# A change to a kernel

A Trainium2 kernel in Tile. Each change is traced through the code before it is run; then its result is given, and at the end why.

## The inputs

From the reference program:

~~~python
D_MODEL = 1024
BATCH = 1
SEQ = 512
DEPTH = 1
N_MEM = 256
GRID_W = 64
HY_W = 512
NA_HEADS = 8
NA_HEAD_DIM = 64
NA_W = NA_HEADS * NA_HEAD_DIM
NA_WIN_ROWS = 8
NA_WIN_COLS = 16
SC_W = 512
XA_HEADS = 4
XA_HEAD_DIM = D_MODEL // XA_HEADS
D_FF = 2816
HY_ORDER = 2
HY_EMB = 33
HY_HIDDEN = 64
HY_FAST_DECAY = 0.3
HY_SLOW_DECAY = 1.5
HY_TARGET = 1e-2
N_BRANCH = 3
EPS = 1e-6
PROJ_W = 3 * HY_W + 3 * NA_W + 3 * SC_W + N_BRANCH * D_MODEL
kernel_name = "hybrid_hyena_natten_shortconv_encoder"
_drawn_inputs = setup_inputs
def setup_inputs(seed: int = 0) -> dict:
    key = jax.random.key(seed)
    ks = jax.random.split(key, 24)
    def nrm(k, shape, scale):
        return jax.random.normal(k, shape, jnp.float32) * scale
    return {
        "x": nrm(ks[0], (BATCH, SEQ, D_MODEL), 1.0),
        "mem": nrm(ks[1], (BATCH, N_MEM, D_MODEL), 1.0),
        "norm_gains": 1.0 + nrm(ks[2], (DEPTH, 6, D_MODEL), 0.05),
        "mem_norm": 1.0 + nrm(ks[3], (DEPTH, D_MODEL), 0.05),
        "w_in": nrm(ks[4], (DEPTH, D_MODEL, PROJ_W), D_MODEL ** -0.5),
        "gate_bias": nrm(ks[5], (DEPTH, N_BRANCH, D_MODEL), 0.02),
        "hy_short_w": nrm(ks[6], (DEPTH, 3, 3 * HY_W), 3 ** -0.5),
        "hy_w1": nrm(ks[7], (DEPTH, HY_EMB, HY_HIDDEN), HY_EMB ** -0.5),
        "hy_b1": nrm(ks[8], (DEPTH, HY_HIDDEN), 0.02),
        "hy_w2": nrm(ks[9], (DEPTH, HY_HIDDEN, HY_HIDDEN), HY_HIDDEN ** -0.5),
        "hy_b2": nrm(ks[10], (DEPTH, HY_HIDDEN), 0.02),
        "hy_w3": nrm(ks[11], (DEPTH, HY_HIDDEN, 2 * HY_ORDER * HY_W), 0.05 * HY_HIDDEN ** -0.5),
        "hy_freq": 1.0 + nrm(ks[12], (DEPTH, 2, HY_HIDDEN), 0.05),
        "hy_bias": nrm(ks[13], (DEPTH, HY_ORDER, HY_W), 0.1),
        "na_rpb": nrm(ks[14], (DEPTH, NA_HEADS, 2 * NA_WIN_ROWS - 1, 2 * NA_WIN_COLS - 1), 0.02),
        "sc_conv_w": nrm(ks[15], (DEPTH, 3, SC_W), 3 ** -0.5),
        "w_branch": nrm(ks[16], (DEPTH, N_BRANCH, HY_W, D_MODEL), HY_W ** -0.5),
        "w_out": nrm(ks[17], (DEPTH, D_MODEL, D_MODEL), D_MODEL ** -0.5),
        "xa_wq": nrm(ks[18], (DEPTH, D_MODEL, D_MODEL), D_MODEL ** -0.5),
        "xa_wkv": nrm(ks[19], (DEPTH, D_MODEL, 2 * D_MODEL), D_MODEL ** -0.5),
        "xa_wo": nrm(ks[20], (DEPTH, D_MODEL, D_MODEL), D_MODEL ** -0.5),
        "ffn_up": nrm(ks[21], (DEPTH, D_MODEL, 2 * D_FF), D_MODEL ** -0.5),
        "ffn_conv": nrm(ks[22], (DEPTH, 3, 2 * D_FF), 3 ** -0.5),
        "ffn_down": nrm(ks[23], (DEPTH, D_FF, D_MODEL), D_FF ** -0.5),
    }
def setup_inputs(seed=0):
    import zlib
    import numpy as np
    out = dict(_drawn_inputs(seed))
    spreads = {}
    factors = {'gate_bias': 8.0, 'hy_b1': 8.0, 'hy_b2': 8.0, 'hy_freq': 8.0, 'na_rpb': 26.761}
    for name, (base, spread) in spreads.items():
        noise = np.random.default_rng([zlib.crc32(name.encode()), seed]).standard_normal(out[name].shape)
        drawn = base * np.exp(spread * noise) if base else spread * noise
        out[name] = __import__('jax').numpy.asarray(drawn.astype(out[name].dtype))
    for name, factor in factors.items():
        out[name] = (out[name] * factor).astype(out[name].dtype)
    return out
~~~

## The kernel

This version passes the check below. Parts that the changes do not touch are left out, as marked.

~~~python
from contextlib import ExitStack
from itertools import islice
import concourse.bass as bass
from concourse import mybir
F32 = mybir.dt.float32
F32R = mybir.dt.float32r
ACT = mybir.ActivationFunctionType
ALU = mybir.AluOpType
AX = mybir.AxisListType
PSUM = bass.MemoryType.PSUM
P = 128
L = 512
D = 1024
M = 256
KD = D // P
CH = 512
# ... lines 17 to 20 left out
GM = 0
GB = GM + 8
HYW = GB + 24
# ... lines 24 to 26 left out
def f(ap):
    return ap.bitcast(F32)
# ... lines 29 to 35 left out
class Trunk:
    def __init__(self, ctx, tc, d, dump=None):
# ... lines 38 to 40 left out
        self.base = ctx.enter_context(tc.tile_pool(name="base", bufs=1))
        self.dram = ctx.enter_context(tc.tile_pool(name="scratch", bufs=1, space=bass.MemoryType.DRAM))
        self.psum = ctx.enter_context(tc.tile_pool(name="psum", bufs=1, space=PSUM))
    def pool(self, name, **kw):
        return self.tc.tile_pool(name=name, bufs=1, reuse_waits="tile", **kw)
    def mm_bank(self):
        return self.psum.tile([P, 512], F32, tag="mm", bufs=4, name="mm")
    def aux_bank(self):
        return self.psum.tile([P, 512], F32, tag="aux", bufs=4, name="aux")
    def tmp(self, tag, shape=(P, 512), bufs=2, dtype=F32):
        return self.little.tile(list(shape), dtype, tag=tag, bufs=bufs, name=tag)
    def high(self, out, in_, scale=1.0):
        self.nc.scalar.activation(out=out, in_=in_, func=ACT.Copy, bias=0.0, scale=scale)
    def low(self, out, in_, high, eng=None):
        (eng or self.nc.vector).tensor_tensor(out=out, in0=in_, in1=f(high), op=ALU.subtract)
    def split(self, out_h, out_l, in_, eng=None):
        self.high(out_h, in_)
        self.low(out_l, in_, out_h, eng)
    def mm3(self, out, a, b, first, last):
        (ah, al), (bh, bl) = a, b
        mm = self.nc.tensor.matmul
        mm(out, ah, bh, start=first, stop=False)
        mm(out, ah, bl, start=False, stop=False)
        mm(out, al, bh, start=False, stop=last)
    def block(self, src):
        h = self.base.tile([P, 1024], F32R, tag="wh", bufs=4, name="wh")
        lo = self.base.tile([P, 1024], F32R, tag="wl", bufs=4, name="wl")
        self.load_split(h[:], lo[:], src)
        return h, lo
    def block_parts(self, src):
        raw, h, lo = (self.base.tile([P, 1024], t, tag=tag, bufs=n, name=tag) for tag, t, n in
# ... lines 72 to 76 left out
    def load_raw(self, src):
        raw = self.base.tile([P, 1024], F32, tag="wr", bufs=3, name="wr")
        self.nc.sync.dma_start(out=raw[:], in_=src)
        return raw
    def load_split(self, h, lo, src, eng=None):
        self.split(h, lo, self.load_raw(src)[:], eng)
    def colvec(self, c):
        return self.cols[:, c : c + 1]
    WARM = 10
    def first_constants(self):
        nc, b = self.nc, self.little
        self.ones = b.tile([P, P], F32, name="ones")
        nc.vector.memset(self.ones[:], 1.0)
        ps = self.aux_bank()
        for i in range(self.WARM):
            nc.tensor.matmul(ps[:, :P], self.ones[:], self.ones[:], start=i == 0, stop=i == self.WARM - 1)
        self.gain0 = b.tile([P, KD], F32, name="gain0")
        nc.sync.dma_start(out=self.gain0[:], in_=self.d["gain0"])
    def constants(self):
        nc, b, d = self.nc, self.little, self.d
        self.cols = b.tile([P, NCOL], F32, name="cols")
        nc.sync.dma_start(out=self.cols[:], in_=d["cols"])
        self.ident = b.tile([P, P], F32, name="ident")
        nc.sync.dma_start(out=self.ident[:], in_=d["ident"])
        self.eps = b.tile([P, 33], F32, name="eps")
        nc.vector.memset(self.eps[:, 0:1], EPS)
# ... lines 103 to 113 left out
    def token_squares(self, tot, n):
        ps = self.aux_bank()
        nt, last = n // P, len(tot) - 1
        for j in range(nt):
            for i, t in enumerate(tot):
                self.nc.tensor.matmul(ps[:, j : j + 1], t[:, j * P : (j + 1) * P], self.ones[:, 0:1],
                                      start=j == i == 0, stop=j == nt - 1 and i == last)
        return ps
    def token_rstd(self, pool, ssq, n):
        nc = self.nc
        nt = n // P
        r = self.rstd(ssq[:, :nt], nt)
        bc = self.aux_bank()
        dg = pool.tile([P, nt, P], F32, name="diag")
        nc.vector.tensor_tensor(out=dg[:], in0=shaped(self.ident[:], 0, [0, nt], [1, P]), in1=shaped(r, 0, [1, nt], [0, P]),
                                op=ALU.mult)
        nc.tensor.matmul(bc[:, :n], self.ones[:], dg[:].rearrange("p a b -> p (a b)"), start=True, stop=True)
        return bc, r
    def load_feature(self, pool, src, n, k):
        raw = pool.tile([P, n], F32, tag="nc_raw", bufs=KD, name="nc_raw")
        self.nc.sync.dma_start(out=raw[:], in_=src[:, k, :])
        return raw
    def squares(self, pool, raw, n, tot, square, add):
        sq = pool.tile([P, n], F32, tag="nc_sq", bufs=4, name="nc_sq")
        if square is self.nc.scalar:
            square.activation(out=sq[:], in_=raw[:], func=ACT.Square)
        else:
            square.tensor_tensor(out=sq[:], in0=raw[:], in1=raw[:], op=ALU.mult)
        if tot is not None:
            add.tensor_tensor(out=sq[:], in0=sq[:], in1=tot[:], op=ALU.add)
        return sq
    def normed(self, pool, keep, raw, bc, n, gcol, name):
        t = pool.tile([P, n], F32, tag="nc_sq", bufs=4, name="nc_t")
        self.nc.vector.scalar_tensor_tensor(out=t[:], in0=raw[:], scalar=self.colvec(gcol), in1=bc, op0=ALU.mult, op1=ALU.mult)
        h = keep.tile([P, n], F32R, tag=name + "h", bufs=KD, name=name + "h")
        lo = keep.tile([P, n], F32R, tag=name + "l", bufs=KD, name=name + "l")
        self.split(h[:], lo[:], t[:])
        return h, lo
    def norm_columns(self, pool, src, n, gcol, name, keep, out):
        raws, tot = [], None
        for k in range(KD):
# ... lines 155 to 202 stand in the diff
        for k in range(KD):
            c = slice(k * P, (k + 1) * P)
# ... lines 205 to 215 stand in the diff
        nc.scalar.activation(out=out, in_=ps, func=ACT.Copy, bias=0.0, scale=self.colvec(w1))
        nc.vector.scalar_tensor_tensor(
# ... lines 218 to 225 stand in the diff
            )
    def sine(self, pool, ps, rows, bcol, fcol):
        nc, v = self.nc, self.nc.vector
        a, t, n = (pool.tile([P, CH], F32, tag=tag, bufs=b, name=tag)[:rows, :] for tag, b in (("hfa", 2), ("hfb", 2), ("dec", 2)))
        sm = self.small
        v.tensor_scalar(out=a, in0=ps, scalar1=sm[:rows, bcol : bcol + 1], scalar2=sm[:rows, fcol : fcol + 1],
                        op0=ALU.add, op1=ALU.mult)
        magic = 12582912.0
        v.tensor_scalar(out=t, in0=a, scalar1=0.15915494309189535, scalar2=magic, op0=ALU.mult, op1=ALU.add)
        v.tensor_scalar(out=n, in0=t, scalar1=-magic, scalar2=None, op0=ALU.add)
        for c in (6.28125, 0.0019353071795864769):
            v.scalar_tensor_tensor(out=a, in0=n, scalar=-c, in1=a, op0=ALU.mult, op1=ALU.add)
# ... lines 238 to 260 stand in the diff
        self.low(hs[64:, :], h2[64:, :], hs[64:, :])
        yield hs
    def filter_mats(self, pool):
        nc, d = self.nc, self.d
        mats = {}
        for n in ("cos", "sin"):
            h, lo = (pool.tile([P, 1024], F32R, name=n + s) for s in "hl")
            for c in self.HALVES:
                raw = pool.tile([P, CH], F32, tag="kt", bufs=4, name="raw")
                nc.sync.dma_start(out=raw[:], in_=d["hy_" + n][:, c])
                self.split(h[:, c], lo[:, c], raw[:], nc.gpsimd)
            mats[n] = tuple(q[:].rearrange("p (a b) -> p a b", a=4) for q in (h, lo))
        self.kd = self.dram.tile([2, 2, P, 8, 256], F32, name="kd")
# ... lines 274 to 290 stand in the diff
            nc.sync.dma_start(out=dec[:], in_=d["decay"][:, t, :])
            part = []
            for i, n in enumerate("ab"):
                ps = self.aux_bank()
                c = slice(i * CH, (i + 1) * CH)
                tt = slice(t * P, (t + 1) * P)
                nc.tensor.matmul(ps[:], hs[:, tt], w3a[:, c], start=True, stop=False)
                nc.tensor.matmul(ps[:], hs[:, tt], w3b[:, c], start=False, stop=True)
                e = pool.tile([P, CH], F32, tag="hf" + n, bufs=2, name="hf")
                nc.vector.tensor_tensor(out=e[:], in0=ps[:], in1=dec[:], op=ALU.mult)
                part.append(e)
            if not t:
                s = part[0][0:1, :]
                nc.vector.tensor_tensor(out=s, in0=s, in1=part[1][0:1, :], op=ALU.add)
                nc.vector.scalar_tensor_tensor(out=s, in0=s, scalar=0.5, in1=bias[:], op0=ALU.mult, op1=ALU.add)
            for n, s in zip("ab", part):
                h = pool.tile([P, CH], F32R, tag="h" + n, bufs=4, name="h" + n)
                lo = pool.tile([P, CH], F32R, tag="l" + n, bufs=4, name="l" + n)
                self.split(h[:], lo[:], s[:])
                ab[n, t] = (h[:], lo[:])
        yield ab
    PLACES = ((0, 1), (6, 3), (4, 5), (2, 7))
    def spectra(self, pool, mats, ab, o):
        nc = self.nc
        half = slice(0, P), slice(P, 2 * P)
        for ri, (n, m) in enumerate((("a", "cos"), ("b", "sin"))):
            def product(tiles, fs):
                ps = self.aux_bank()
                for t in tiles:
                    self.mm3(ps[:], tuple(q[:, t, fs] for q in mats[m]), ab[n, t], t == tiles[0], t == tiles[-1])
                return ps
            four, two = product((0,), half[0]), product((1,), half[0])
            odd = [product((2, 3), half[ft]) for ft in range(2)]
            plus, minus = (pool.tile([P, CH], F32, tag="od", bufs=2, name="od") for _ in range(2))
            self.high(minus[:], two[:])
            nc.vector.tensor_tensor(out=plus[:], in0=four[:], in1=minus[:], op=ALU.add)
            nc.vector.tensor_tensor(out=minus[:], in0=four[:], in1=minus[:], op=ALU.subtract)
            for ft, ev in enumerate((plus, minus)):
                for side in range(2):
                    k = pool.tile([P, CH], F32, tag="kt", bufs=4, name="kt")
                    if not ri:
                        nc.vector.tensor_tensor(out=k[:], in0=ev[:], in1=odd[ft][:], op=ALU.subtract if side else ALU.add)
                    elif not side:
                        nc.vector.scalar_tensor_tensor(out=k[:], in0=odd[ft][:], scalar=-1.0, in1=ev[:], op0=ALU.mult, op1=ALU.subtract)
                    else:
                        nc.vector.tensor_tensor(out=k[:], in0=odd[ft][:], in1=ev[:], op=ALU.subtract)
                    nc.sync.dma_start(out=self.kd[o, :, :, self.PLACES[2 * side + ft][ri], :].rearrange("c p x -> p c x"),
                                      in_=k[:].rearrange("p (a b) -> p a b", a=2))
            yield
    def hyena_consts(self, pool):
        nc, d = self.nc, self.d
        self.waves = {}
        raws = [pool.tile([P, 2048], F32, tag="ab", bufs=2, name="raw") for _ in range(2)]
        for i, n in enumerate(("f", "e", "o")):
            raw = raws[i % 2][:, i // 2 * 1024 : (i // 2 + 1) * 1024]
            nc.sync.dma_start(out=raw, in_=d["hy_" + n])
# ... lines 347 to 354 stand in the diff
    def conv_in(self, pool, v):
        nc = self.nc
        sh, sl = (pool.tile([P, 4, 256], F32R, tag="s" + q, bufs=1, name="s" + q) for q in "hl")
        for i in range(2):
            tr = self.aux_bank()
            for r in range(4):
                nc.tensor.transpose(tr[:, r * P : (r + 1) * P], shaped(v[i][:], r, [4, P]), self.ident[:])
            cs = slice(i * P, (i + 1) * P)
            t3 = tr[:].rearrange("p (a b) -> p a b", a=4)
            self.split(sh[:, :, cs], sl[:, :, cs], t3)
        return sh, sl
    def conv_forward(self, pool, c, o, folded):
        nc, v = self.nc, self.nc.vector
        sh, sl = folded
        k = pool.tile([P, 8, 256], F32, tag="kst", bufs=1, name="kst")
        for i in range(2):
            nc.sync.dma_start(out=k[:, 4 * i : 4 * i + 4], in_=self.kd[o, c, :, 4 * i : 4 * i + 4])
        wh, wl = self.waves["f"]
        def sums(r):
            ps = self.aux_bank()
            for cs in range(2):
                w = slice((2 * r + cs) * P, (2 * r + cs + 1) * P)
                self.mm3(ps[:, cs * 256 : (cs + 1) * 256], (wh[:, w], wl[:, w]), (sh[:, r, :], sl[:, r, :]), cs == 0, cs == 1)
            return ps
        even, odd, plus = (pool.tile([P, 1024], F32, tag="fly" + q, bufs=1, name="fly") for q in "eop")
        for out, r in ((even, 0), (odd, 1)):
            low, high = out[:, 0:512], out[:, 512:1024]
# ... lines 382 to 384 left out
            if r:
                high = shaped(out[:], 768, [-256, 2], [1, 256])
# ... lines 387 to 394 left out
        a, b = (pool.tile([P, 2048], F32, tag="ab", bufs=2, name="ab") for _ in range(2))
# ... lines 396 to 402 left out
        for t, op, eng in ((a, ALU.add, v), (b, ALU.subtract, nc.gpsimd)):
            def part(i, step):
                return shaped(t[:], 256 * i, [256 * step, 2], [1, 256])
            eng.tensor_tensor(out=part(0, 4), in0=part(0, 4), in1=part(1, 4), op=op)
            eng.tensor_tensor(out=part(6, -4), in0=part(6, -4), in1=part(3, 4), op=op)
            eng.tensor_tensor(out=part(1, 2), in0=part(0, 6), in1=part(4, -2), op=ALU.add)
            eng.tensor_tensor(out=part(5, 2), in0=part(0, 6), in1=part(4, -2), op=ALU.subtract)
        return a, b
    def conv_split(self, pool, y):
        out = []
        for t, q in zip(y, "cs"):
            h, lo = (self.products.tile([P, 4, 256], F32R, tag="y" + q + s, bufs=1, name="y" + q + s) for s in "hl")
            self.split(h[:], lo[:], shaped(t[:], 256, [512, 4], [1, 256]))
            out.append((h, lo))
        return out
    def conv_back(self, y, gate):
        nc = self.nc
        for i in range(2):
            uw = self.aux_bank()
            for n, q in enumerate("eo"):
                for m in range(4):
                    ft, cs = m // 2, m % 2
                    part, c = 2 * n + ft, slice(i * P, (i + 1) * P)
                    fs = slice(m * 256, (m + 1) * 256)
                    self.mm3(uw[:, n * 256 : (n + 1) * 256], tuple(t[:, part, c] for t in y[cs]), tuple(t[:, fs] for t in self.waves[q]),
                             n == 0 and m == 0, n == 1 and m == 3)
            g = shaped(gate[i][:], 0, [1, 2], [2, 256])
# ... lines 430 to 483 stand in the diff
            if step >= 2:
                h, bp = (step - 2) // 2, step % 2
                if step % 4 == 2:
                    po = self.aux_bank()
                self.na_values(h, bp, turned.pop(step - 2), v, po)
                if step % 4 == 1:
                    hi, lo = (yp.tile([P, L], F32R, tag="yb" + q, bufs=4, name="yb" + q) for q in "hl")
                    src = shaped(po[:], 7 * 16 + 15, [128, 4], [-16, 8], [-1, 16])
                    nat = [[16, 4], [64, 8], [1, 16]]
                    self.high(shaped(hi[:], 0, *nat), src)
                    self.low(shaped(lo[:], 0, *nat), src, shaped(hi[:], 0, *nat))
                    out.append((hi[:], lo[:]))
            if 1 <= step < 17:
                turned[step - 1] = self.na_turn(pool, weights.pop(step - 1), step % 2)
            next(between, None)
# ... lines 499 to 506 stand in the diff
            qa = pool.tile([P, L], F32R, tag="qa", bufs=4, name="qa")
            src = shaped(pq[own, :], 7 * 64 + 15, [16, 4], [-64, 8], [-1, 16])
            self.high(qa[own, :].rearrange("p (b r c) -> p b r c", b=4, r=8), src)
            self.low(qa[oth, :].rearrange("p (b r c) -> p b r c", b=4, r=8), src,
                     qa[own, :].rearrange("p (b r c) -> p b r c", b=4, r=8))
            ka = pool.tile([P, L], F32R, tag="ka", bufs=4, name="ka")
            kb = pool.tile([P, L], F32R, tag="kb", bufs=3, name="kb")
            self.high(ka[own, :], pk[own, :])
            self.low(ka[oth, :], pk[own, :], ka[own, :])
            nc.sync.dma_start(out=f(kb[oth, :]), in_=f(ka[own, :]))
            nc.sync.dma_start(out=f(kb[own, :]), in_=f(ka[oth, :]))
            out.append([qa, ka, kb, None])
        return out
    def na_weights(self, pool, h, bp, head, mask):
        nc, d = self.nc, self.d
        qa, ka, kb, gm = head
        if gm is None:
            g = pool.tile([P, 8, 48], F32, tag="rpb", bufs=1, name="rpb")
            src = bass.AP(d["na_rpb"].tensor, d["na_rpb"].offset + h * 16 * 720, [[48, 8], [720, 16], [1, 384]])
            nc.sync.dma_start(out=g[:].rearrange("p r x -> p (r x)"), in_=src)
            gm = head[3] = []
            for i, x0 in enumerate((16, 8, 0)):
                t = pool.tile([P, 8, 32], F32, tag="gm", bufs=4, name="gm")
                nc.gpsimd.tensor_tensor(out=t[:], in0=g[:, :, x0 : x0 + 32], in1=shaped(mask[:], 32 * i, [0, 8], [1, 32]),
                                        op=ALU.add)
                gm.append(t)
        ps = self.aux_bank()
# ... lines 534 to 554 left out
        pt = pool.tile([P, 512], F32, tag="npt", bufs=2, name="npt")
# ... lines 556 to 567 left out
    def softmax(self, pool, out, s, scale):
        nc = self.nc
        nm, sm, rs = (self.tmp("smx" + q, (P, 2), bufs=4) for q in "msr")
        nc.vector.tensor_reduce(out=nm[:], in_=s[:], axis=AX.X, op=ALU.max, negate=True)
        if scale != 1.0:
            nc.vector.tensor_scalar(out=nm[:], in0=nm[:], scalar1=scale, scalar2=None, op0=ALU.mult)
        for i in range(2):
            nc.scalar.activation(out=out[:, i, :], in_=s[:, i, :], func=ACT.Exp, bias=nm[:, i : i + 1], scale=scale,
                                 accum_out=sm[:, i : i + 1])
        nc.vector.reciprocal(out=rs[:], in_=sm[:])
        for i in range(2):
            nc.vector.tensor_scalar(out=out[:, i, :], in0=out[:, i, :], scalar1=rs[:, i : i + 1], scalar2=1.0,
                                    op0=ALU.mult, op1=ALU.mult)
    def split_tiles(self, pool, name, ys):
        out = []
        for y in ys:
            h, lo = (pool.tile([P, L], F32R, tag=name + q, bufs=4, name=name + q) for q in "hl")
            self.split(h[:], lo[:], y[:])
            out.append((h[:], lo[:]))
# ... lines 587 to 594 stand in the diff
        for k in range(4):
            c = slice(i * 512 + k * P, i * 512 + (k + 1) * P)
            self.mm3(ps[:], (w[0][:, c], w[1][:, c]), y[k], k == 0, k == 3)
        return ps
    BESIDE = 14
    def merge_first(self, pool, dp, x, ya, yc, out):
        nc = self.nc
        gs, gb = [], []
        out.append((gs, gb))
        for i in range(2):
            gs.append(self.gate(pool, 0, 2 * dp + i, x, "gsum", 4))
            yield
        w = self.block(self.d["w_branch"][dp, 0])
# ... lines 608 to 610 left out
        yield
        gc = []
        for i in range(2):
            gc.append(self.gate(pool, 2, 2 * dp + i, x, "gtmp", 2))
            yield
        w = self.block(self.d["w_branch"][dp, 2])
        for i in range(2):
            ps = self.branch(w, i, yc)
            nc.vector.tensor_tensor(out=gc[i][:], in0=ps[:], in1=gc[i][:], op=ALU.mult)
            nc.gpsimd.tensor_tensor(out=gs[i][:], in0=gs[i][:], in1=gc[i][:], op=ALU.add)
# ... lines 621 to 637 left out
    def token_product(self, wres, src, lhs, gain, gain2, ht, between=()):
# ... lines 639 to 648 left out
        late = []
        for j in range(4):
            js = slice(j * P, (j + 1) * P)
            banks = []
# ... lines 653 to 671 left out
    def rstd_sqrt(self, ssq, rest=None):
        nc, v = self.nc, self.nc.vector
        bias = self.eps[:, 0:1]
        if rest is not None:
            e = self.tmp("rste", (P, 1), bufs=4)
            v.tensor_scalar(out=e[:], in0=rest, scalar1=1.0 / D, scalar2=EPS, op0=ALU.mult, op1=ALU.add)
            bias = e[:]
# ... lines 679 to 688 left out
    HALVES = (slice(0, 512), slice(512, 1024))
# ... lines 690 to 710 left out
        h, lo = (t[:, j // 2] for t in ht)
# ... lines 712 to 737 left out
    def memory_values(self, vm, mem, n):
        banks = [self.mm_bank() for _ in range(2)]
        for kp in range(4):
# ... lines 741 to 752 left out
        ps = self.mm_bank()
        self.project_all(ps, w, ht)
        h, lo = (pool.tile([P, L], F32R, tag="qo" + s, bufs=10, name="xq") for s in "hl")
# ... lines 756 to 826 left out
    LATE = 6
    def mlp_down(self, yp, act):
# ... lines 829 to 832 left out
        for n in range(2):
            banks = [self.mm_bank() for _ in range(4)]
            ws = []
# ... lines 836 to 839 left out
            late = self.LATE if n else 0
            for kp in range(KF // 2):
                ws.append(self.block(d["ffn_down"][n, kp]))
                for k in (2 * kp, 2 * kp + 1):
                    if k < KF - late:
                        for j in range(4):
                            one(j, k)
            for j in range(4):
                for k in range(KF - late, KF):
                    one(j, k)
                junk = yp.tile([P, 512], F32, tag="y1", bufs=2, name="y1")
                self.square_sum(acc[j][:, n : n + 1], banks[j][:], junk[:])
                nc.vector.tensor_tensor(out=ys[n][j][:], in0=banks[j][:], in1=gain[:, n * 512 : (n + 1) * 512], op=ALU.mult)
# ... lines 853 to 855 left out
                x = self.xr[j]
                rows = slice(j * P, (j + 1) * P)
                for i, c in enumerate(self.HALVES):
                    nc.vector.scalar_tensor_tensor(out=x[:, c], in0=ys[i][j][:], scalar=r[:, 0:1], in1=x[:, c],
                                                   op0=ALU.mult, op1=ALU.add)
                    nc.sync.dma_start(out=d["out"][rows, c], in_=x[:, c])
    def go(self):
        tc, nc, d = self.tc, self.nc, self.d
        right, left = ExitStack(), ExitStack()
        def on_right(name):
# ... lines 866 to 915 stand in the diff
        fill = beside()
        with self.pool("products") as self.products, self.pool("spectral") as sp:
            self.hyena_consts(sp)
            parts = ((0, 0), (0, 1), (1, 0), (1, 1))
            last = None
            for n, (o, c) in enumerate(parts):
                next(fill)
                y = self.conv_forward(sp, c, o, folded)
                next(fill)
                if last:
                    self.conv_back(*last)
                next(fill)
                if n < 3:
                    o2, c2 = parts[n + 1]
                    folded = self.conv_in(hy, vx[4 * o2 + 2 * c2 : 4 * o2 + 2 * c2 + 2])
                last = self.conv_split(sp, y), vx[4 * o + 4 + 2 * c : 4 * o + 6 + 2 * c]
            next(fill)
            next(fill)
            self.conv_back(*last)
            for _ in fill:
                pass
        yp = on_right("y")
        ya = self.split_tiles(yp, "ya", vx[8:])
        yc = self.split_tiles(yp, "yc", yc)
        left.close()
        gp = on_right("gates")
        with self.pool("natten") as na:
            first = []
# ... lines 944 to 947 left out
        for n, _ in enumerate(gates, self.BESIDE + 1):
# ... lines 949 to 1011 left out
def host(a):
# ... lines 1013 to 1025 left out
    w_in = a["w_in"][0]
# ... lines 1027 to 1056 left out
    dec = np.exp((-t * deltas).astype(np.float64)).astype(f32)[order]
# ... lines 1058 to 1079 left out
    at = np.arange(32)[None, :]
    mask = []
    for b, base in ((0, 0), (1, 8), (3, 32)):
        first = np.clip(16 * b + back - 8, 0, 48) - base
# ... lines 1084 to 1100 left out
~~~

## The check

Each version is built for the chip and then run in the instruction-level simulator with its race detector on. The run must end, and the outputs must be finite and agree with the reference within bounds. A version can fail by a data race, a semaphore race, a deadlock, NaN or inf, wrong values, a read of memory that it has not written, or a refusal by the build. The simulator fills memory that was never written with NaN and refuses most reads of bytes that still belong to an earlier tile. Tile gives a tile its slot at its first write; tiles of one tag take their slots in the order in which the code first writes them, while other ready work may be reordered; a deadlock over slots is found when the kernel is built.

## Change 1, to the kernel above

~~~diff
--- before.py
+++ after.py
@@ -155,48 +155,79 @@
             raws.append(self.load_feature(pool, src, n, k))
             tot = self.squares(pool, raws[k], n, tot, self.nc.scalar, self.nc.vector)
         yield
-        bc, _ = self.token_rstd(pool, self.token_squares([tot], n), n)
+        bc, _ = self.token_rstd(pool, self.token_squares([tot[:]], n), n)
         out += zip(*[self.normed(pool, keep, raws[k], bc[:, :n], n, gcol + k, name) for k in range(KD)])
         yield
-    def open_input(self, pool, keep, ahead):
-        nc = self.nc
-        xh, xl, blocks, raws = [], [], [], []
+    def open_input(self, pn, pf, keep, ahead, small):
+        nc = self.nc
+        eh, el, raws = [], [], []
+        def feature():
+            k = len(raws)
+            raws.append(self.load_feature(pn, self.d["xt"], L, k))
+            g = self.gain0[:, k : k + 1]
+            h = pf.tile([P, L], F32R, tag="h" + "ab"[k // 4], bufs=4, name="eh")
+            lo = pf.tile([P, L], F32R, tag="l" + "ab"[k // 4], bufs=4, name="el")
+            self.high(h[:], raws[k][:], g)
+            nc.vector.scalar_tensor_tensor(out=lo[:], in0=raws[k][:], scalar=g, in1=f(h[:]), op0=ALU.mult, op1=ALU.subtract)
+            eh.append(h)
+            el.append(lo)
+        banks = [self.mm_bank() for _ in range(4)]
+        ws = []
+        def part(b, ks):
+            h, lo = ws[b]
+            for k in ks:
+                c = slice(k * P, (k + 1) * P)
+                self.mm3(banks[b][:], (h[:, c], lo[:, c]), (eh[k][:], el[k][:]), k == 0, k == KD - 1)
         first = self.block_parts(ahead[0])
+        feature()
+        ws.append(next(first))
+        feature()
+        next(first)
+        feature()
+        ws.append(self.block(ahead[1]))
+        feature()
+        ws.append(self.block(ahead[2]))
+        for k in range(4, KD):
+            feature()
+        small()
+        self.constants()
+        ws.append(self.block(ahead[3]))
+        part(0, range(4))
+        part(1, range(4))
+        part(2, range(4))
+        sine = self.filter_net(pf, self.hy)
+        next(sine)
+        for k in range(4, KD):
+            for b in range(3):
+                part(b, (k,))
+        wide = [pf.tile([P, 1024], F32, tag="w3" + n, bufs=1, name="sq") for n in "ab"]
+        sq = [pn.tile([P, L], F32, tag="nc_sq", bufs=4, name="nc_sq")[:] for _ in range(4)] + [t[:, c] for t in wide for c in self.HALVES]
         for k in range(KD):
-            if k < 2:
-                blocks = [next(first)]
-            if k in (2, 5):
-                blocks.append(self.block(ahead[len(blocks)]))
-            raws.append(self.load_feature(pool, self.d["xt"], L, k))
-            if k == 1:
-                self.constants()
-            g = self.gain0[:, k : k + 1]
+            nc.scalar.activation(out=sq[k], in_=raws[k][:], func=ACT.Square)
+        next(sine)
+        ssq = self.token_squares(sq, L)
+        part(3, range(4))
+        bc, r = self.token_rstd(pn, ssq, L)
+        part(3, range(4, KD))
+        self.token_scale = pf.tile([P, P], F32, name="token_scale")
+        nc.vector.tensor_copy(out=self.token_scale[:, 0:4], in_=r)
+        scale = pf.tile([P, L], F32, name="scale")
+        self.high(scale[:], bc[:])
+        def scaled(b):
+            t = self.tap() if b == 3 else pf.tile([P, L], F32, tag="scaled", bufs=3, name="scaled")
+            nc.vector.tensor_tensor(out=t[:], in0=banks[b][:], in1=scale[:], op=ALU.mult)
+            return t
+        def norm(k):
+            t = pn.tile([P, L], F32, tag="nc_sq", bufs=4, name="nc_t")
+            nc.vector.scalar_tensor_tensor(out=t[:], in0=raws[k][:], scalar=self.gain0[:, k : k + 1], in1=scale[:],
+                                           op0=ALU.mult, op1=ALU.mult)
             h = keep.tile([P, L], F32R, tag="xh", bufs=KD, name="xh")
             lo = keep.tile([P, L], F32R, tag="xl", bufs=KD, name="xl")
-            self.high(h[:], raws[k][:], g)
-            nc.vector.scalar_tensor_tensor(out=lo[:], in0=raws[k][:], scalar=g, in1=f(h[:]), op0=ALU.mult, op1=ALU.subtract)
-            xh.append(h)
-            xl.append(lo)
-        tot = []
-        for k in range(KD):
-            late = k >= 4
-            sq = self.squares(pool, raws[k], L, tot.pop() if k % 4 else None, nc.scalar if k % 2 else nc.vector,
-                              nc.vector if late else nc.gpsimd)
-            tot.append(sq)
-        banks = [self.project(w, (xh, xl)) for w in blocks[:2]]
-        ssq = self.token_squares(tot, L)
-        banks.append(self.project(blocks[2], (xh, xl)))
-        bc, r = self.token_rstd(pool, ssq, L)
-        self.token_scale = keep.tile([P, P], F32, name="token_scale")
-        nc.vector.tensor_copy(out=self.token_scale[:, 0:4], in_=r)
-        self.scale = keep.tile([P, L], F32, name="scale")
-        self.high(self.scale[:], bc[:])
-        self.keep = keep
-        return (xh, xl), banks
-    def scaled(self, ps):
-        t = self.keep.tile([P, L], F32, tag="scaled", bufs=2, name="scaled")
-        self.nc.vector.tensor_tensor(out=t[:], in0=ps[:], in1=self.scale[:], op=ALU.mult)
-        return t
+            self.split(h[:], lo[:], t[:])
+            return h, lo
+        return (eh, el), scaled, norm, sine
+    def tap(self):
+        return self.ht.tile([P, L], F32, tag="tap", bufs=1, name="tap")
     def project(self, src, x, n=L):
         h, lo = self.block(src) if isinstance(src, bass.AP) else src
         ps = self.mm_bank()
@@ -205,11 +236,12 @@
             self.mm3(ps[:, :n], (h[:, c], lo[:, c]), (x[0][k][:], x[1][k][:]), k == 0, k == KD - 1)
         return ps
     def projections(self, srcs, x):
-        ws = [self.block(src) for src in srcs[:2]]
-        for i in range(len(srcs)):
-            if i + 2 < len(srcs):
-                ws.append(self.block(srcs[i + 2]))
-            yield self.project(ws[i], x)
+        srcs = iter(srcs)
+        ws = [self.block(src) for src in islice(srcs, 2)]
+        yield
+        while ws:
+            ws += [self.block(src) for src in islice(srcs, 1)]
+            yield self.project(ws.pop(0), x)
     def conv3(self, out, ps, col, spare=False):
         nc = self.nc
         w0, w1, w2 = col
@@ -218,8 +250,9 @@
             out=out[:, 1:L], in0=ps[:, 0 : L - 1], scalar=self.colvec(w0), in1=out[:, 1:L], op0=ALU.mult, op1=ALU.add
         )
         if spare:
-            self.high(ps[:, 1:L], ps[:, 1:L], self.colvec(w2))
-            nc.gpsimd.tensor_tensor(out=out[:, 0 : L - 1], in0=out[:, 0 : L - 1], in1=ps[:, 1:L], op=ALU.add)
+            t = self.tap()
+            self.high(t[:, 1:L], ps[:, 1:L], self.colvec(w2))
+            nc.gpsimd.tensor_tensor(out=out[:, 0 : L - 1], in0=out[:, 0 : L - 1], in1=t[:, 1:L], op=ALU.add)
         else:
             nc.vector.scalar_tensor_tensor(
                 out=out[:, 0 : L - 1], in0=ps[:, 1:L], scalar=self.colvec(w2), in1=out[:, 0 : L - 1], op0=ALU.mult, op1=ALU.add
@@ -238,23 +271,24 @@
         v.tensor_scalar(out=t, in0=a, scalar1=PI, scalar2=-PI, op0=ALU.min, op1=ALU.max)
         nc.scalar.activation(out=n, in_=t, func=ACT.Sin)
         return n
+    def filter_small(self, pool):
+        d = self.d
+        self.small = pool.tile([P, 64], F32, name="hysmall")
+        self.z = pool.tile([P, CH], F32, tag="dec", bufs=2, name="z")
+        self.w12 = pool.tile([33, 64], F32, name="w1"), pool.tile([64, P], F32, name="w2")
+        for out, n in ((self.small[:, 0:4], "small"), (self.w12[0][:], "w1"), (self.w12[1][:], "w2")):
+            self.nc.sync.dma_start(out=out, in_=d["hy_" + n])
+        self.nc.sync.dma_start(out=self.z[:33, :], in_=d["z"])
     def filter_net(self, pool, keep):
-        nc, d = self.nc, self.d
-        sm = pool.tile([P, 64], F32, name="hysmall")
-        nc.sync.dma_start(out=sm[:, 0:4], in_=d["hy_small"])
-        self.small = sm
-        z = pool.tile([P, CH], F32, tag="dec", bufs=2, name="z")
-        nc.sync.dma_start(out=z[:33, :], in_=d["z"])
-        w1 = pool.tile([33, 64], F32, name="w1")
-        nc.sync.dma_start(out=w1[:], in_=d["hy_w1"])
-        w2 = pool.tile([64, P], F32, name="w2")
-        nc.sync.dma_start(out=w2[:], in_=d["hy_w2"])
+        nc = self.nc
+        w1, w2 = self.w12
         ps = self.aux_bank()
-        nc.tensor.matmul(ps[:64, :], w1[:], z[:33, :], start=True, stop=True)
+        nc.tensor.matmul(ps[:64, :], w1[:], self.z[:33, :], start=True, stop=True)
         h1 = self.sine(pool, ps[:64, :], 64, 0, 1)
         yield
         ps = self.aux_bank()
         nc.tensor.matmul(ps[:], w2[:], h1, start=True, stop=True)
+        yield
         h2 = self.sine(pool, ps[:], P, 2, 3)
         hs = keep.tile([P, L], F32, tag="vx2", bufs=4, name="h2s")[:].bitcast(F32R)
         self.high(hs, h2)
@@ -274,17 +308,15 @@
         return mats
     def filter_taps(self, pool, hs, o):
         nc, d = self.nc, self.d
-        bias = self.mats.tile([1, CH], F32, tag="od", bufs=2, name="hybias")
-        nc.sync.dma_start(out=bias[:], in_=d["hy_bias"][:, o, :])
-        w3a = pool.tile([P, 1024], F32R, name="w3a")
-        w3b = pool.tile([P, 1024], F32R, name="w3b")
+        w3a, w3b = (pool.tile([P, 1024], F32R, tag="w3" + n, bufs=1, name="w3" + n) for n in "ab")
         raw = self.load_raw(d["hy_w3"][o])
         w3 = pool.tile([P, 1024], F32, tag="w3", bufs=1, name="w3")
         for i, op in enumerate((ALU.add, ALU.subtract)):
             nc.gpsimd.tensor_tensor(out=w3[:, i * CH : (i + 1) * CH], in0=raw[:, 0:CH], in1=raw[:, CH:], op=op)
-        self.split(w3a[:64, :], w3b[:64, :], w3[:64, :], nc.gpsimd)
-        self.split(w3b[64:, :], w3a[64:, :], w3[64:, :], nc.gpsimd)
+        self.split(w3a[:], w3b[:], w3[:], nc.gpsimd)
         yield
+        bias = self.mats.tile([1, CH], F32, tag="od", bufs=2, name="hybias")
+        nc.sync.dma_start(out=bias[:], in_=d["hy_bias"][:, o, :])
         ab = {}
         for t in range(4):
             dec = pool.tile([P, CH], F32, tag="dec", bufs=2, name="dec")
@@ -347,8 +379,7 @@
             h, lo = (pool.tile([P, 1024], F32R, name="wave" + n + q) for q in "hl")
             self.split(h[:], lo[:], raw, nc.gpsimd if i else None)
             self.waves[n] = (h, lo)
-    def hyena_project(self, pool, blk, ps):
-        got = self.scaled(ps)
+    def hyena_project(self, pool, blk, got):
         t = pool.tile([P, L], F32, tag="vx%d" % (blk // 4), bufs=4, name="vx")
         self.conv3(t[:], got[:], [HYW + tap * 12 + blk for tap in range(3)], blk not in (0, 1, 4))
         return t
@@ -430,54 +461,54 @@
             nc.vector.tensor_tensor(out=g, in0=uw[:].rearrange("p (a b) -> p a b", a=2), in1=g, op=ALU.mult)
     def short_conv(self, pool, banks, i, out):
         nc = self.nc
-        cg = self.scaled(next(banks))
+        cg = pool.tile([P, L], F32, tag="scg", bufs=1, name="scg")
+        self.high(cg[:], next(banks)[:])
         yield
-        px = self.scaled(next(banks))
         cx = pool.tile([P, L], F32, tag="scx", bufs=1, name="scx")
-        nc.gpsimd.tensor_tensor(out=cx[:], in0=px[:], in1=cg[:], op=ALU.mult)
+        nc.vector.tensor_tensor(out=cx[:], in0=next(banks)[:], in1=cg[:], op=ALU.mult)
         t = pool.tile([P, L], F32, tag="sct", bufs=1, name="sct")
         self.conv3(t[:], cx[:], [SCW + tap * 4 + i for tap in range(3)])
         yield
-        pb = self.scaled(next(banks))
         y = pool.tile([P, L], F32, tag="yc", bufs=4, name="yc")
-        nc.gpsimd.tensor_tensor(out=y[:], in0=pb[:], in1=t[:], op=ALU.mult)
+        nc.vector.tensor_tensor(out=y[:], in0=next(banks)[:], in1=t[:], op=ALU.mult)
         out.append(y)
         yield
     BASES = (0, 8, 24, 32)
-    def values(self, pool, x):
+    def values(self, pool, x, ws):
         nc = self.nc
         banks = [self.mm_bank() for _ in range(4)]
         for kp in range(4):
-            h, lo = self.block(self.d["w_v"][0, kp])
+            h, lo = ws[kp]
             for kk in range(2):
                 k = 2 * kp + kk
                 c = slice(kk * 512, (kk + 1) * 512)
                 for j in range(4):
                     js = slice(j * P, (j + 1) * P)
                     self.mm3(banks[j][:], tuple(x[s][k][:, js] for s in range(2)), (h[:, c], lo[:, c]), k == 0, k == KD - 1)
-        vd = self.dram.tile([8, 64, CH], F32, name="vd")
+        self.vd = self.dram.tile([8, 64, CH], F32, name="vd")
         for j in range(4):
-            t = pool.tile([P, CH], F32, tag="npt", bufs=2, name="vraw")
+            t = pool.tile([P, CH], F32, tag="scaled", bufs=3, name="vraw")
             self.high(t[:], banks[j][:], self.token_scale[:, j : j + 1])
-            nc.sync.dma_start(out=vd[2 * j : 2 * j + 2], in_=t[:])
+            nc.sync.dma_start(out=self.vd[2 * j : 2 * j + 2], in_=t[:])
+    def value_tiles(self, pool):
         v = {}
         for b in range(4):
             for j in range(2):
                 t = pool.tile([P, CH], F32, tag="v", bufs=8, name="v")
-                nc.sync.dma_start(out=t[:], in_=vd[4 * j : 4 * j + 4, self.BASES[b] : self.BASES[b] + 32, :])
+                self.nc.sync.dma_start(out=t[:], in_=self.vd[4 * j : 4 * j + 4, self.BASES[b] : self.BASES[b] + 32, :])
                 v[b, j] = t
         return v
     def natten(self, pool, yp, x, between):
         nc, d = self.nc, self.d
         mask = pool.tile([P, 4, 32], F32, name="mask")
         nc.sync.dma_start(out=mask[:, 0:3], in_=d["na_mask"])
-        out, heads, weights, turned, v = [], {}, {}, {}, None
+        v = self.value_tiles(pool)
+        out, heads, weights, turned = [], {}, {}, {}
         for step in range(18):
             h, bp = step // 2, step % 2
             if step < 16:
                 if not step:
                     heads[0], heads[1] = self.na_project(pool, 0, x)
-                    v = self.values(pool, x)
                 if step % 4 == 2 and step < 12:
                     heads[h + 1], heads[h + 2] = self.na_project(pool, step // 4 + 1, x)
                 weights[step] = self.na_weights(pool, h, bp, heads[h], mask)
@@ -499,8 +530,8 @@
         return out
     def na_project(self, pool, hp, x):
         nc, d = self.nc, self.d
-        pq = self.scaled(self.project(d["w_in"][12 + hp], x))
-        pk = self.scaled(self.project(d["w_in"][16 + hp], x))
+        pq = self.project(d["w_in"][12 + hp], x)
+        pk = self.project(d["w_in"][16 + hp], x)
         out = []
         for e in range(2):
             own, oth = slice(64 * e, 64 * e + 64), slice(64 - 64 * e, 128 - 64 * e)
@@ -587,8 +618,8 @@
         return out
     def gate(self, pool, b, dt, x, tag, bufs):
         g = pool.tile([P, L], F32, tag=tag, bufs=bufs, name=tag)
-        self.nc.vector.tensor_tensor(out=g[:], in0=self.project(self.d["w_in"][36 + 8 * b + dt], x)[:], in1=self.scale[:], op=ALU.mult)
-        self.nc.scalar.activation(out=g[:], in_=g[:], func=ACT.Sigmoid, bias=self.colvec(GB + 8 * b + dt), scale=1.0)
+        ps = self.project(self.d["w_in"][36 + 8 * b + dt], x)
+        self.nc.scalar.activation(out=g[:], in_=ps[:], func=ACT.Sigmoid, bias=self.colvec(GB + 8 * b + dt), scale=1.0)
         return g
     def branch(self, w, i, y):
         ps = self.mm_bank()
@@ -866,50 +897,62 @@
             return right.enter_context(self.pool(name, side="right"))
         def on_left(name):
             return left.enter_context(self.pool(name))
-        hp = on_right("ht")
-        hy = on_left("hyena")
+        hp = self.ht = on_right("ht")
+        hy = self.hy = on_left("hyena")
         w_in = d["w_in"]
         vx = [None] * 12
-        with self.pool("norm1") as pn:
-            self.first_constants()
-            mine = [0, 1, 4, 5, 8, 9]
-            x, early = self.open_input(pn, hp, [w_in[i] for i in mine])
-        early = dict(zip(mine, early))
-        def columns(*blocks):
-            for i in blocks:
-                vx[i] = self.hyena_project(hy, i, early[i] if i in early else self.project(w_in[i], x))
-        with self.pool("mats") as self.mats, self.pool("filters") as pf:
-            net = self.filter_net(pf, hy)
-            next(net)
-            columns(0, 1)
-            hs = next(net)
-            columns(4, 5)
-            mats = self.filter_mats(self.mats)
-            taps = self.filter_taps(pf, hs, 0)
-            next(taps)
-            columns(8)
-            ab = next(taps)
-            columns(9)
-            sp = self.spectra(self.mats, mats, ab, 0)
-            next(sp)
-            columns(2)
-            next(sp)
-            folded = self.conv_in(hy, [vx[0], vx[1]])
-            taps = self.filter_taps(pf, hs, 1)
-            next(taps)
-            ab = next(taps)
-            columns(3)
-            sp = self.spectra(self.mats, mats, ab, 1)
-            next(sp)
-            columns(6)
-            next(sp)
-        columns(7)
+        early = (0, 1, 4, 5)
+        def column(i, ps):
+            vx[i] = self.hyena_project(hy, i, ps)
+        with self.pool("filters", side="right") as pf:
+            with self.pool("norm1") as pn:
+                self.first_constants()
+                raw, scaled, norm, sine = self.open_input(pn, pf, hp, [w_in[i] for i in early], lambda: self.filter_small(pf))
+                got = [scaled(b) for b in range(3)]
+                wv = [self.block(d["w_v"][0, 0])]
+                got.append(scaled(3))
+                hs = next(sine)
+                taps = self.filter_taps(pf, hs, 0)
+                wv.append(self.block(d["w_v"][0, 1]))
+                x = [norm(k) for k in range(4)]
+                wv.append(self.block(d["w_v"][0, 2]))
+                x += [norm(k) for k in range(4, KD)]
+                x = tuple(zip(*x))
+                next(taps)
+                wv.append(self.block(d["w_v"][0, 3]))
+            for i, ps in zip(early, got):
+                column(i, ps)
+            self.values(pf, raw, wv)
+            hyena = (8, 9, 2, 3, 6, 7, 10, 11)
+            banks = self.projections([w_in[i] for i in hyena + (28, 32, 24, 29, 33, 25, 30, 34, 26, 31, 35, 27)], x)
+            blocks = iter(hyena)
+            def columns():
+                column(next(blocks), next(banks))
+            with self.pool("mats") as self.mats:
+                next(banks)
+                mats = self.filter_mats(self.mats)
+                ab = next(taps)
+                columns()
+                sp = self.spectra(self.mats, mats, ab, 0)
+                next(sp)
+                columns()
+                next(sp)
+                folded = self.conv_in(hy, [vx[0], vx[1]])
+                taps = self.filter_taps(pf, hs, 1)
+                next(taps)
+                columns()
+                ab = next(taps)
+                columns()
+                sp = self.spectra(self.mats, mats, ab, 1)
+                next(sp)
+                columns()
+                next(sp)
+        columns()
         yc = []
         sc = on_left("short")
         def beside():
-            banks = self.projections([w_in[i] for i in (10, 11, 28, 32, 24, 29, 33, 25, 30, 34, 26, 31, 35, 27)], x)
             for i in (10, 11):
-                vx[i] = self.hyena_project(hy, i, next(banks))
+                columns()
                 yield
             for i in range(4):
                 yield from self.short_conv(sc, banks, i, yc)
~~~

### Trace

1. The diff, hunk by hunk.
   - `norm_columns`: `token_squares` now receives `tot[:]`.
   - `open_input`: rewritten. Raw splits go to `pf` tags `ha/la/hb/lb`, four `mm` banks stay open, squares go to `nc_sq` and the `w3a/w3b` slots, and `scaled` and `norm` become closures. `tap()` is new, in `self.ht`, tag `tap`, `bufs=1`.
   - `projections`: an iterator with a leading bare `yield`.
   - `conv3`: the `spare` branch writes a `tap` tile instead of `ps` in place.
   - `filter_small`/`filter_net`/`filter_taps`: loads moved, one more `yield`, `w3a/w3b` split over the full height.
   - `hyena_project` takes an already scaled operand or a bank. `short_conv` and `na_project` read banks directly.
   - `values`/`value_tiles`: split, `vd` kept on `self`, staging in tag `scaled`.
   - `gate`: Sigmoid straight from the bank.
   - `go`: reordered; `filters` on the right outside `norm1`.

2. `token_squares([tot[:]], n)`: the body slices `t[:, j * P : ...]`, which works on an access pattern. In `open_input`, `sq` has 8 entries: four `nc_sq` slots and two halves each of two `[P, 1024]` tiles, each 512 wide. With 8 entries the matmul starts at `j == i == 0` and stops at j=3, i=7. One start clears the bank, and later columns overwrite as their bits are clear, which agrees with the PSUM page of the Trainium skill. Closed.

3. Are the four `mm` banks used by anything else while open? `banks` takes all 4 slots. `project` is first called from `projections`, after `scaled(0..3)` have read every bank. `values` takes four banks too, and by then the readers are traced. Its bank tiles are read by the `vraw` copies before the projections reuse them. No wait of a slot on itself appears here.

4. Weight slots: `wh` has 4. `ws` takes 0 to 3. `wv[0]` takes the slot of `ws[0]`, whose last use, `part(0, (7,))`, is already traced. `wv[1]` to `wv[3]` follow `ws[1]` to `ws[3]`, all used by `part(3, range(4, KD))`. `values` reads all four `wv` before `projections` makes its first `block` (the generator body starts at `next(banks)`, after `values`). Closed.

5. `sine` count: `filter_net` yields after h1, after the second matmul, and at `hs`. `open_input` consumes two, and `hs = next(sine)` the third. `z` is written by `small()` before the first `next(sine)`. Tag `dec` has 2 slots: z, h1's `n`, then h2's `n` replaces z, whose matmul is earlier. `cols` is loaded by `constants()` before `colvec` is used. Closed.

6. `w3a/w3b`: F32 squares first, then F32R tiles of the same tags; the squares' readers are in `token_squares`, before `next(taps)`. The new full-height split gives `w3a` = W_hi and `w3b` = W_lo in both halves. `hs` holds high in rows 0–63 and low in 64–127. The two matmuls sum h·W_hi + l·W_hi + h·W_lo + l·W_lo, the same four terms as before if the omitted host duplicates the rows as the old split required. The value question closes.

7. `eh/el` occupy all 4 slots of each of `ha`, `la`, `hb`, `lb`. `filter_taps` writes these tags after its second `next`, `ab = next(taps)`, which comes after `values` has read `raw`. Staging `vraw` in tag `scaled`, `bufs=3`: three earlier tiles are `got[0..2]`, read by columns 0, 1, 4 before `values`. The fourth `vraw` waits on the first one's DMA. Closed.

8. Tag `tap`, one slot in `self.ht`. The fourth operand comes from `t = self.tap() if b == 3 else pf.tile(...)`; `got.append(scaled(3))` writes it with a `tensor_tensor`, so it holds the only slot. Its readers are whatever `column` does with `got[3]`. By hand: `zip(early, got)` with `early = (0, 1, 4, 5)` gives (0, got[0]), (1, got[1]), (4, got[2]), (5, got[3]).

9. Does block 5 take the `spare` branch? `self.conv3(t[:], got[:], [...], blk not in (0, 1, 4))`: for 0, 1 and 4 the flag is False; for 5 it is True. So inside `conv3`, `ps` is `got[3][:]`, the `tap` tile. The calls read it first through ACT Copy with `w1` and the vector op with `w0`. Then `t = self.tap()` asks for another tile of the same tag, and `self.high(t[:, 1:L], ps[:, 1:L], self.colvec(w2))` is its first write and at the same time a read of the old tile.

10. Can the slot be freed beforehand? The new tile gets its slot at that activation. The slot is free only when the old tile is released, and a release depends on all accessors of the old tile. That activation is one of them. It therefore waits for a release that waits for it. No second slot exists (`bufs=1`), and no other tile carries the read. Reordering other ready work does not help, since one instruction sits on both sides.

11. Do the later spare blocks share this? For 8, 9, 2, 3, 6, 7, 10, 11 `ps` is an `mm` bank, so `tap` is written and read by the Pool add, then released; these would be sound. The Pool add reads SBUF only, as the PSUM page demands of GpSimd. The cycle is confined to block 5.

12. Remaining places. `short_conv`: VectorE takes one PSUM input, `next(banks)[:]`, and one SBUF input, legal. `na_project`: `low` reads bank and SBUF, legal. Generator order: 8 hyena blocks, six `columns()` before `beside` (five in `mats`, one after) plus two in it, makes eight, then twelve short-conv banks; matching. `ht` outlives every `tap`. A space total for `filters` plus `norm1` is not formed here.

13. Weighing: step 10 is certain on every schedule, and it is met while the kernel is built, when slots are assigned. No other fault followed from the steps. The expected result is a deadlock over the single `tap` slot at block 5.

Verdict before the run: it deadlocks (chance of passing: 4 in 100).

### Result

The version deadlocked.

~~~text
DeadlockException: Deadlock detected!
Tile tap_479 (needed by I-480, InstActivation from kernel.py::53) is waiting for a slot of tag 'tap' (without tag= or offset=, a tile's tag is its name) of pool 'ht' (bufs=1); all of that tag's slots are held by tap_373.
Tile wh_1230 (needed by I-1234, InstActivation from kernel.py::53) is waiting for a slot of tag 'wh' (without tag= or offset=, a tile's tag is its name) of pool 'base' (bufs=4); all of that tag's slots are held by wh_1013, wh_1089, wh_1167, wh_892.
Tile mm_1095 (needed by I-1096, InstMatmult from kernel.py::62) is waiting for a slot of tag 'mm' (without tag= or offset=, a tile's tag is its name) of pool 'psum' (bufs=4); all of that tag's slots are held by mm_1019, mm_721, mm_797, mm_898.
Tile wr_1420 (needed by I-1421, InstDMACopy from kernel.py::79) is waiting for a slot of tag 'wr' (without tag= or offset=, a tile's tag is its name) of pool 'base' (bufs=3); all of that tag's slots are held by wr_1232, wr_1325, wr_1363.
Tile kst_1689 (needed by I-1690, InstDMACopy from kernel.py::402) is waiting for a slot of tag 'kst' (without tag= or offset=, a tile's tag is its name) of pool 'spectral' (bufs=1); all of that tag's slots are held by kst_1454.
If the tiles on a line above must be live at the same time, raise bufs= for their tag or give some of them another tag.
  line 1140, in kernel: with _tile.TileContext(nc) as tc, ExitStack() as ctx:
~~~

## Trying a fix

Step 10 found this fault: `tap_479` is the `self.tap()` tile of block 5 in `conv3`, needed by activation I-480, and `tap_373` is the tile from `scaled(3)` that I-480 reads. The other message lines are likely the queue behind it. Block 5 needs the non-spare branch; `bufs=2` would cost space.

~~~diff
--- before.py
+++ after.py
@@ -382,5 +382,5 @@
     def hyena_project(self, pool, blk, got):
         t = pool.tile([P, L], F32, tag="vx%d" % (blk // 4), bufs=4, name="vx")
-        self.conv3(t[:], got[:], [HYW + tap * 12 + blk for tap in range(3)], blk not in (0, 1, 4))
+        self.conv3(t[:], got[:], [HYW + tap * 12 + blk for tap in range(3)], blk not in (0, 1, 4, 5))
         return t
     def conv_in(self, pool, v):
~~~

Block 5 now reads `got[3]` with one activation and two vector instructions and asks for no second `tap`, so the slot is released before block 8 writes its own. The arithmetic is the same multiply and add, and no tile grows. The remaining risk is a fault that the deadlock hid: left-out lines that still use a removed attribute, the space of `filters` beside `norm1`, or a value error. The printed slot counts show no further cycle. Chance of passing: 87 in 100.

The patched version passed the check.

The run confirms that the slot cycle is gone and that no other fault shows in the check; the patched version was not run on a chip. The patch cures the fault for the check. It gives up the ScalarE multiply and Pool add for block 5, whose third term moves to VectorE. `tap` with `bufs=2`, or a tag of its own for the tile of `scaled(3)`, would also remove this cycle if the space allows; neither was run.

## Why change 1 failed

The rule is that a tile's release waits for every instruction that accesses it, so one instruction cannot read the tile in a one-slot tag and also be the first write of the next tile of that tag. It comes from Tile's slot handling, and the build reports it. Before the change, `scaled` drew from its own tag and the spare branch overwrote `ps` in place with `self.high(ps[:, 1:L], ps[:, 1:L], self.colvec(w2))`, so it asked for no slot.

On a chip. The build stops while the instructions are being ordered, so no program exists and nothing reaches a chip.

The trace in hindsight. The forecast before the run was right, and steps 8 to 10 decided it. The counts recounted hold: eight hyena blocks against six `columns()` before `beside` and two in it, and twelve short-conv banks. Step 6 rested on the left-out host packing of `w3` and said so; step 12 left the space total open. The patched version's pass settles both doubts for the check, along with the `mm`, `wh` and `scaled` slot orders, since it differs from the failing version only in the tuple.

To carry over. When a helper allocates from a one-slot tag, check whether any caller passes it a tile of that same tag as input: with one slot, an instruction that reads the old tile and first writes the new one can never be placed. The same holds with more slots when that instruction reads every tile that holds one.
